# Transformer blocks with differential attention, retention, mLSTM and gated feed-forward layers

A Trainium2 kernel in Tile, and a series of changes to it. Each change is traced through the code, then its result is given.

The kernel works through a planned list of weight slabs; each half slab is loaded as `raw`, split into F32R `hi` and `lo` tiles, and multiplied on TensorE into PSUM. PSUM is shared by two tags of four banks each, `mm` mostly for the slab products and `aux` for most of the rest. Side work is hung on slabs with `at`: a PE hook issues its matmuls, and a post hook becomes a generator in `pending`. Every `slot()` advances each entry of `pending` by one step in list order, so a `yield` decides in which pass the rest of a post is issued. Waits between engines follow from the recorded reads and writes, and a tile takes its slot at its first write, once the accessors of the slot's former tile are done.

## The inputs

The reference program's inputs, by name, type and shape:

~~~text
x: float32 [1, 256, 1024]
p: float32 [1, 1, 256, 256]
g_mix: float32 [1, 1024]
w_in: float32 [1, 1024, 8192]
lam_q1: float32 [1, 64]
lam_k1: float32 [1, 64]
lam_q2: float32 [1, 64]
lam_k2: float32 [1, 64]
g_diff_sub: float32 [1, 128]
g_ret_sub: float32 [1, 4, 256]
w_branch_diff: float32 [1, 1024, 1024]
w_branch_ret: float32 [1, 1024, 1024]
w_out: float32 [1, 1024, 1024]
g_mlp: float32 [1, 1024]
w_ff1: float32 [1, 1024, 4096]
w_ff2: float32 [1, 4096, 1024]
g_ple: float32 [1, 1024]
w_ple_gate: float32 [1, 1024, 1024]
w_ple: float32 [1, 256, 1024]
g_final: float32 [1024]
l0_norm_mix_2: float32 [1024]
l0_mlstm_w_in_2: float32 [1024, 3080]
l0_mlstm_b_gates_2: float32 [8]
l0_mlstm_head_norm_2: float32 [4, 256]
l0_mlstm_w_out_2: float32 [1024, 1024]
l0_norm_ffn_2: float32 [1024]
l0_ffn_w_up_2: float32 [1024, 5632]
l0_ffn_conv_w_2: float32 [3, 5632]
l0_ffn_conv_b_2: float32 [5632]
l0_ffn_w_down_2: float32 [2816, 1024]
l1_norm_mix_2: float32 [1024]
l1_sconv_w_in_2: float32 [1024, 3072]
l1_sconv_conv_w_2: float32 [3, 1024]
l1_sconv_conv_b_2: float32 [1024]
l1_sconv_w_out_2: float32 [1024, 1024]
l1_norm_ffn_2: float32 [1024]
l1_ffn_w_up_2: float32 [1024, 5632]
l1_ffn_conv_w_2: float32 [3, 5632]
l1_ffn_conv_b_2: float32 [5632]
l1_ffn_w_down_2: float32 [2816, 1024]
final_norm_2: float32 [1024]
~~~

## The kernel

This version passes the check below. Parts that the changes do not touch are left out, as marked.

~~~python
import math
from contextlib import ExitStack
import numpy as np
import concourse.bass as bass
import concourse.tile as tile
from concourse import mybir
from concourse._compat import with_exitstack
F32 = mybir.dt.float32
F32R = mybir.dt.float32r
ACTF = mybir.ActivationFunctionType
ALU = mybir.AluOpType
AXX = mybir.AxisListType.X
P = 128
T = 256
D = 1024
EPS = 1e-6
LAM_INIT = 0.8 - 0.6 * math.exp(-0.3 * 0)
LNEXP = "natural_log_exp_and_others"
NBUF = 6
NRAW = 5
NWARM = 9
NRAWUP = 2
JOINT = (("q0", "k0"), ("wo0", "wo1"), ("f1_0", "f1_1"), ("pg0", "pg1"), ("mq0", "mk0"), ("mw0", "mw1"), ("ug0", "uv0"))
NUP = 2816 // 256
NPAR = 65 + 176 + 2
GAINS = [
# ... lines 27 to 32 left out
    def slab(name, w, k0, nk, cl):
        index[name] = len(slabs)
        slabs.append((name, w, k0, nk, cl))
# ... lines 36 to 87 left out
def block_kernel(ctx: ExitStack, tc: tile.TileContext, I, out):
    nc = tc.nc
    V, S, G, TE = nc.vector, nc.scalar, nc.gpsimd, nc.tensor
    const = ctx.enter_context(tc.tile_pool(name="const", bufs=1))
    wpool = ctx.enter_context(tc.tile_pool(name="w", bufs=3))
    big = ctx.enter_context(tc.tile_pool(name="big", bufs=11))
    work = ctx.enter_context(tc.tile_pool(name="work", bufs=2))
    psum = ctx.enter_context(tc.tile_pool(name="psum", bufs=4, space=bass.MemoryType.PSUM))
    def bigt(name, dt=F32, cols=2048):
        return big.tile([P, 2056], dt, tag="big", name=name)[:, 0:cols]
    def c8(t):
        return t.rearrange("p (c t) -> p c t", t=T)
    def mmbank(name):
        return psum.tile([P, 512], F32, tag="mm", name=name)
    def aux(name):
        return psum.tile([P, 512], F32, tag="aux", name=name)
    def wk(name, cols, tag=None, bufs=2, parts=P):
        return work.tile([parts, cols], F32, tag=tag or name, name=name, bufs=bufs)
    def b2(ap):
        return ap.unsqueeze(1).to_broadcast([P, 2, T])
    def pr(ap):
        return ap.rearrange("p (c t) -> p c t", c=2)
    slabs, index, order = _plan()
    NS = len(slabs)
# ... lines 112 to 116 left out
    def geometry(i):
        name, w, k0, nk, cl = slabs[i]
        return nk // 2, 64 if name == "mg" else 2048 // nk
    def dma_to(n):
        while state["dma"] < min(n, len(order)):
# ... lines 122 to 124 left out
            raw = wpool.tile([P, 1024], F32, tag="raw", name=f"raw_{name}_{s}", bufs=NRAW)
# ... lines 126 to 129 left out
    def high_to(n):
        while state["high"] < min(n, len(order)):
# ... lines 132 to 134 left out
            hi = wpool.tile([P, 1024], F32R, tag="hi", name=f"hi_{slabs[i][0]}_{s}", bufs=NBUF)
# ... lines 136 to 138 left out
    def split_to(n):
        while state["split"] < min(n, len(order)):
# ... lines 141 to 144 left out
            lo = wpool.tile([P, 1024], F32R, tag="lo", name=f"lo_{slabs[i][0]}_{s}", bufs=NBUF)
# ... lines 146 to 149 left out
    def advance(gen):
        try:
            next(gen)
            return True
        except StopIteration:
            return False
    def slot():
        high_to(state["done"] + NBUF)
        pending[:] = [(i, g) for i, g in pending if advance(g)]
        split_to(state["done"] + NBUF)
        while state["done"] < len(order) and order[state["done"]] in used:
            state["done"] += 1
    STAT = 10 ** 6
    def drain(upto=None):
        while True:
            now = [(i, g) for i, g in pending if upto is None or i <= upto]
            if not now:
                return
            for e in now:
                if not advance(e[1]):
                    pending.remove(e)
    def later(i, f):
        def gen():
            r = f()
            if r is not None:
                yield from r
        pending.append((i, gen()))
    def need(i, s):
        split_to(order.index((i, s)) + 1)
# ... lines 179 to 200 left out
    hooks_pe, hooks_post, hooks_mid = {}, {}, {}
    def at(name, pe=None, post=None, off=0, mid=False):
        i = index[name] + off
        if mid:
            hooks_mid.setdefault(i, []).append((pe, post))
            return
        if pe:
            hooks_pe.setdefault(i, []).append(pe)
        if post:
            hooks_post.setdefault(i, []).append(post)
# ... lines 211 to 236 left out
        def piece(s):
            for m in range(nm):
                pe_b(ps, i, xh, xl, range(4 * s, 4 * s + 4), m, s == 0 and m == 0, s == 1 and m == nm - 1)
# ... lines 240 to 244 left out
        def piece(s):
            for t in range(2):
                pe_a(ps, i, xh, xl, range(4 * s, 4 * s + 4), t, s == 0 and t == 0, s == 1 and t == 1)
        halves(i, piece)
        after(i, lambda: post(ps))
    def joint(names, xh, xl, stat_pe, stat_post, posts, early=None, wait=1):
        idx = [index[n] for n in names]
        pss = [mmbank(f"ps_{n}") for n in names]
        def stat():
            drain()
            stat_pe()
            stat_post()
        def tail():
            if early is None:
                stat()
            for i, ps, post in zip(idx, pss, posts):
                later(i, lambda ps=ps, post=post: post(ps))
            for i in idx:
                for f in hooks_post.pop(i, []):
                    later(i, f)
        for ks in (range(0, 4), range(4, 6), range(6, 8)):
            for i, ps in zip(idx, pss):
                need(i, ks[0] // 4)
                for m in range(2):
                    pe_b(ps, i, xh, xl, ks, m, ks[0] == 0 and m == 0, ks[0] == 6 and m == 1)
                if ks[0] != 4:
                    used.add((i, ks[0] // 4))
                if i == idx[1] and ks[0] == early:
                    stat()
                if ks[0] != 6 or i == idx[0]:
                    slot()
        for i in idx:
            if i in hooks_pe:
                for f in hooks_pe.pop(i):
                    f()
        if wait:
            slot()
            tails.append((idx[1] + wait, tail))
        else:
            slot()
            tail()
    with tc.manual_schedule():
# ... lines 287 to 289 left out
        par = const.tile([P, NPAR], F32, name="par")
        nc.scalar.dma_start(out=par[:, 0:8], in_=I["par"][:, 0:8])
        first = [wpool.tile([P, 1024], F32, tag="raw", name=f"raw_{n}", bufs=NRAW) for n in range(4)]
# ... lines 293 to 300 left out
        ones = const.tile([P, P], F32, name="ones")
        V.memset(ones, 1.0 / D)
        epst = const.tile([P, 1], F32, name="epst")
        V.memset(epst, EPS)
        warm = aux("warm")
        for _ in range(NWARM):
            TE.matmul(warm[:, 0:P], lhsT=ones, rhs=ones, start=True, stop=True)
        ident = const.tile([P, P], F32, name="ident")
        nc.gpsimd.dma_start(out=ident, in_=I["c_ident"])
        lamt = wk("lamt", 768, tag="lg")[:, 0:T].rearrange("p (j d) -> p j d", j=4)
        cD = bigt("cD")
        maskT = const.tile([P, 384], F32, name="maskT")
        def newton(v, y0, w, name, out_t=None, parts=P, eps=EPS):
# ... lines 314 to 316 left out
            V.tensor_scalar(out=t, in0=t, scalar1=-0.5, scalar2=1.5, op0=ALU.mult, op1=ALU.add)
            r = out_t if out_t is not None else wk(f"nr_{name}", w, tag=f"nr{w}", parts=parts, bufs=1 if w == T else 2)
            V.tensor_tensor(out=r, in0=t, in1=y0, op=ALU.mult)
            return r
        def rs_act(v, w, name, parts=P):
            y0 = wk(f"y0_{name}", w, tag=f"y0{w}", parts=parts)
            S.activation(y0, v, ACTF.Ln, bias=epst[0:parts, :])
            S.activation(y0, y0, ACTF.Exp, scale=-0.5)
            return y0
# ... lines 326 to 328 left out
        def gcol(n, c=0):
            return par[:, goff[n] + c:goff[n] + c + 1]
        sqt = {}
        def sq_new(key):
            sqt[key] = wk(f"sqa_{key}", 512, tag="sqb" if key == "n5" else "sqa", bufs=1)
        def sq_add(key, src, j, scale=None):
            dst = sqt[key] if j == 0 else wk(f"sq_{key}_{j}", 512, tag="sq512", bufs=2)
            if scale is None:
                S.activation(dst, src, ACTF.Square)
            else:
                for c in range(2):
                    S.activation(dst[:, c * T:(c + 1) * T], src[:, c, :], ACTF.Square, scale=scale(2 * j + c))
            if j:
                V.tensor_tensor(out=sqt[key], in0=sqt[key], in1=dst, op=ALU.add)
            if j == 3:
                s = wk(f"sqs_{key}", T, tag="ssb" if key == "n5" else "ssa", bufs=1)
                V.tensor_tensor(out=s, in0=sqt[key][:, 0:T], in1=sqt[key][:, T:512], op=ALU.add)
                sqt[key] = s
        def split_gain(src, hv, lv, j, g, cs=(0, 1)):
            for c in cs:
                S.activation(hv[:, 2 * j + c, :], src[:, c, :], ACTF.Copy, scale=g(2 * j + c))
            for c in cs:
                V.scalar_tensor_tensor(out=lv[:, 2 * j + c, :], in0=src[:, c, :], scalar=g(2 * j + c),
                                       in1=hv[:, 2 * j + c, :].bitcast(F32), op0=ALU.mult, op1=ALU.subtract)
        def split_plain(src, hv, lv):
            S.activation(hv, src, ACTF.Copy)
            yield
            V.tensor_tensor(out=lv, in0=src, in1=hv.bitcast(F32), op=ALU.subtract)
        r1 = wk("r1", T, bufs=1)
        r1q = wk("r1q", T, bufs=1)
        r1c = wk("r1c", 2, bufs=1)
        lam = wk("lam", 1, bufs=1)
        def x_split(j, cs=(0, 1)):
            split_gain(xT[:, 2 * j:2 * j + 2, :], hhv, hlv, j, lambda c: gcol("g_mix", c), cs)
        sq_new("n1")
        for n in range(4):
            for tag, dt, d in (("hi", F32R, hi_t), ("lo", F32R, lo_t)):
                t = wpool.tile([P, 1024], dt, tag=tag, name=f"{tag}_{n}", bufs=NBUF)
                d[order[n]] = t.rearrange("p (k n) -> p k n", k=4)
        def first_split(n, ks):
            rv, hv, lv = first[n].rearrange("p (k n) -> p k n", k=4)[:, ks, :], hi_t[order[n]][:, ks, :], lo_t[order[n]][:, ks, :]
            S.activation(hv, rv, ACTF.Copy)
            V.tensor_tensor(out=lv, in0=rv, in1=hv.bitcast(F32), op=ALU.subtract)
        for k in range(2):
            x_split(0, (k,))
# ... lines 374 to 384 left out
        def r1_pe():
            pv = aux("pv_n1")
            TE.matmul(pv[:, 0:T], lhsT=ones, rhs=sqt["n1"], start=True, stop=True)
            store["pv1"] = pv
        def r1_post():
            pv = store.pop("pv1")
            y0 = rs_act(pv[:, 0:T], T, "n1")
            newton(pv[:, 0:T], y0, T, "n1", r1)
            V.tensor_scalar(out=r1q, in0=r1, scalar1=0.125, scalar2=None, op0=ALU.mult)
        def col_pe(key, r):
            def f():
                pc = aux(f"pc_{key}")
                for t in range(2):
                    TE.transpose(pc[:, t * P:(t + 1) * P], r[:, t * P:(t + 1) * P], ident)
                store[key] = pc
            return f
        def col_post(key, rc):
            def f():
                pc = store.pop(key)
                V.tensor_copy(rc, pc[:, 0:T].rearrange("p (t n) -> p t n", n=P)[:, :, 0])
            return f
        qt, kt = {}, {}
        def post_q(j):
            def f(ps):
                qt[j] = wk(f"qt{j}", 512, tag="qt", bufs=2)
                V.tensor_tensor(out=pr(qt[j]), in0=pr(ps), in1=b2(r1q), op=ALU.mult)
            return f
        def post_k(j):
            def f(ps):
                kt[j] = wk(f"kt{j}", 512, tag="kt", bufs=3)
                V.tensor_tensor(out=pr(kt[j]), in0=pr(ps), in1=b2(r1), op=ALU.mult)
            return f
        def post_tok(dst, j, rc):
            def f(ps):
                for t in range(2):
                    S.activation(dst[:, t, j * T:(j + 1) * T], ps[:, t * T:(t + 1) * T], ACTF.Copy, scale=rc[:, t:t + 1])
            return f
        def post_tok_split(dh, dl, j, rc, o):
            def f(ps):
                for t in range(2):
                    S.activation(dh[:, t, o:o + T], ps[:, t * T:(t + 1) * T], ACTF.Copy, scale=rc[:, t:t + 1])
                yield
                for t in range(2):
                    V.scalar_tensor_tensor(out=dl[:, t, o:o + T], in0=ps[:, t * T:(t + 1) * T], scalar=rc[:, t:t + 1],
                                           in1=dh[:, t, o:o + T].bitcast(F32), op0=ALU.mult, op1=ALU.subtract)
            return f
        def weighed(ps, w, name):
            s_ = wk(f"w_{name}", 384, tag="a")
            V.tensor_tensor(out=s_, in0=ps[:, 0:384], in1=w, op=ALU.mult)
            sp = work.tile([P, 768], F32R, tag="lg", name=f"ws_{name}", bufs=2)
            S.activation(sp[:, 0:384], s_, ACTF.Copy)
            V.tensor_tensor(out=sp[:, 384:768], in0=s_, in1=sp[:, 0:384].bitcast(F32), op=ALU.subtract)
            return sp
        def mix(o, sp, blocks):
            for q, (c, vh, vl) in enumerate(blocks):
                h_, l_ = sp[:, c:c + P], sp[:, 384 + c:384 + c + P]
                TE.matmul(o, lhsT=h_, rhs=vh, start=q == 0, stop=False)
                TE.matmul(o, lhsT=l_, rhs=vh, start=False, stop=False)
                TE.matmul(o, lhsT=h_, rhs=vl, start=False, stop=q == len(blocks) - 1)
        def post_scaled(dst, j, r):
            def f(ps):
                V.tensor_tensor(out=dst[:, 2 * j:2 * j + 2, :], in0=pr(ps), in1=b2(r), op=ALU.mult)
            return f
        def lam_calc():
            pl = wk("pl", T, tag="nt256", bufs=1)[:, 0:64]
            sl_ = wk("sl", 2, bufs=1)
            for j in range(2):
                V.tensor_tensor(out=pl, in0=lamt[:, 2 * j, :], in1=lamt[:, 2 * j + 1, :], op=ALU.mult)
                V.tensor_reduce(out=sl_[:, j:j + 1], in_=pl, op=ALU.add, axis=AXX)
            S.activation(sl_, sl_, ACTF.Exp)
            V.tensor_tensor(out=lam, in0=sl_[:, 0:1], in1=sl_[:, 1:2], op=ALU.subtract)
            V.tensor_scalar(out=lam, in0=lam, scalar1=LAM_INIT, scalar2=None, op0=ALU.add)
            gd = wk("gd", 1, bufs=1)
            V.tensor_scalar(out=gd, in0=gcol("g_diff_sub"), scalar1=1.0 - LAM_INIT, scalar2=None, op0=ALU.mult)
            store["gd"] = gd
        va = bigt("va").rearrange("p (t n) -> p t n", t=2)
        yah, yal = bigt("yah", F32R), bigt("yal", F32R)
        yahv, yalv = c8(yah), c8(yal)
        def attention(h, base):
            st = {}
            slope = 2.0 ** (-8.0 * (h + 1) / 8)
            def s0_pe():
                q, k = qt[h // 2], kt[h // 2]
                c0 = (h % 2) * T
                st["sc"] = [aux(f"sc{h}_{c}") for c in range(2)]
                for o, n, qo in ((0, T, P), (T, P, 0)):
                    for c in range(2):
                        r = slice(64 * c, 64 * c + 64)
                        TE.matmul(st["sc"][c][:, o:o + n], lhsT=q[r, c0 + qo:c0 + qo + P], rhs=k[r, c0:c0 + n],
                                  start=True, stop=True)
            def s0_post():
                lg = wk(f"lg{h}", 768, tag="lg", bufs=2).rearrange("p (c n) -> p c n", c=2)
# ... lines 477 to 479 left out
                nm = wk(f"nm{h}", 4, tag="nm")
                V.tensor_reduce(out=nm[:, 0:2], in_=lg[:, :, 0:T], op=ALU.max, axis=AXX, negate=True)
                V.tensor_reduce(out=nm[:, 2:4], in_=lg[:, :, T:384], op=ALU.max, axis=AXX, negate=True)
                del st["sc"]
                yield
                sm = wk(f"sm{h}", 4, tag="sm")
                for b, sl in ((0, slice(0, T)), (2, slice(T, 384))):
                    for c in range(2):
                        S.activation(lg[:, c, sl], lg[:, c, sl], ACTF.Exp, bias=nm[:, b + c:b + c + 1],
                                     accum_out=sm[:, b + c:b + c + 1])
                st["lg"], st["sm"] = lg, sm
            def s0b_post():
# ... lines 492 to 494 left out
                a = wk(f"a{h}", 384, tag="a")
                for b, sl in ((0, slice(0, T)), (2, slice(T, 384))):
                    V.tensor_scalar(out=lg[:, 1, sl], in0=lg[:, 1, sl], scalar1=sm[:, b + 1:b + 2], scalar2=None, op0=ALU.mult)
                    V.scalar_tensor_tensor(out=a[:, sl], in0=lg[:, 0, sl], scalar=sm[:, b:b + 1], in1=lg[:, 1, sl],
                                           op0=ALU.mult, op1=ALU.subtract)
                st["a"] = a
            def s1_pe():
                a = st.pop("a")
                pa = aux(f"pa{h}")
                TE.transpose(pa[:, 0:P], a[:, T:384], ident)
                TE.transpose(pa[:, P:T], a[:, 0:P], ident)
                TE.transpose(pa[:, T:384], a[:, P:T], ident)
                st["pa"] = pa
            def s1_post():
                at_ = wk(f"aT{h}", 384, tag="aT")
                S.copy(at_, st.pop("pa")[:, 0:384])
                st["aT"] = at_
            def s2_pe():
                at_ = st.pop("aT")
                py = aux(f"py{h}")
                hs = slice(h * P, (h + 1) * P)
                TE.matmul(py[:, 0:P], lhsT=at_[:, 0:P], rhs=va[:, 0, hs], start=True, stop=True)
                TE.matmul(py[:, P:T], lhsT=at_[:, P:T], rhs=va[:, 0, hs], start=True, stop=False)
                TE.matmul(py[:, P:T], lhsT=at_[:, T:384], rhs=va[:, 1, hs], start=False, stop=True)
                st["py"] = py
            def s2_post():
                py = st.pop("py")
                y = wk(f"ya{h}", T, tag="ya")
                S.copy(y, py[:, 0:T])
                ss = wk(f"ass{h}", 2, tag="ss2")
                jk = wk(f"ysq{h}", T, tag="ysq")
                for t in range(2):
                    ts = slice(t * P, (t + 1) * P)
                    S.activation(jk[:, ts], py[:, ts], ACTF.Square, scale=P ** -0.5, accum_out=ss[:, t:t + 1])
                y0 = rs_act(ss, 2, f"a{h}")
                yield
# ... lines 531 to 535 left out
            def s3_pe():
                y = st.pop("y")
                pt = aux(f"pyt{h}")
                for t in range(2):
                    ts = slice(t * P, (t + 1) * P)
                    TE.transpose(pt[:, ts], y[:, ts], ident)
                st["pt"] = pt
            def s3_post():
                pt = st.pop("pt")
                S.activation(yahv[:, h, :], pt[:, 0:T], ACTF.Copy, scale=store["gd"])
                yield
                V.scalar_tensor_tensor(out=yalv[:, h, :], in0=pt[:, 0:T], scalar=store["gd"],
                                       in1=yahv[:, h, :].bitcast(F32), op0=ALU.mult, op1=ALU.subtract)
            at("q0", s0_pe, s0_post, base)
            at("q0", None, s0b_post, base + 1)
# ... lines 551 to 555 left out
        def retention(h, base):
            st = {}
            def r0_pe():
                ps = aux(f"rs{h}")
                TE.matmul(ps[:, 0:T], lhsT=krt[:, h, 0:P], rhs=qrt[:, h, :], start=True, stop=True)
                TE.matmul(ps[:, T:384], lhsT=krt[:, h, P:T], rhs=qrt[:, h, P:T], start=True, stop=True)
                st["ps"] = ps
            def r0_post():
                st["s"] = weighed(st.pop("ps"), cD[:, 384 * (h + 1):384 * (h + 2)], f"r{h}")
            def r1_pe_():
                s_ = st.pop("s")
                py = aux(f"ry{h}")
                hs = slice(h * T, (h + 1) * T)
                mix(py[:, 0:T], s_, [(0, vrh[:, 0, hs], vrl[:, 0, hs])])
                mix(py[:, T:512], s_, [(P, vrh[:, 0, hs], vrl[:, 0, hs]), (T, vrh[:, 1, hs], vrl[:, 1, hs])])
                st["py"] = py
            def r1_post_():
                py = pr(st.pop("py"))
                ss = wk(f"rss{h}", 2, tag="ss2")
                jk = wk(f"rsq{h}", T, tag="ysq")
                S.copy(yn[:, :, h * T:(h + 1) * T], py)
                for t in range(2):
                    S.activation(jk, py[:, t, :], ACTF.Square, scale=T ** -0.5, accum_out=ss[:, t:t + 1])
                y0 = rs_act(ss, 2, f"r{h}")
                yield
# ... lines 581 to 585 left out
        at("va1", None, lam_calc)
        i, ps0 = index["q0"], [mmbank(f"ps_{n}") for n in ("q0", "k0")]
        for c in range(4):
            for j in range(2):
# ... lines 590 to 594 left out
        def r1_tail():
            drain()
            r1_pe()
            r1_post()
            for j, post in enumerate((post_q(0), post_k(0))):
                later(i, lambda j=j, post=post: post(ps0[j]))
# ... lines 601 to 604 left out
        def r1c_tail():
            col_pe("c1", r1)()
            later(i, col_post("c1", r1c))
            later(i, lambda: post_tok(va, 0, r1c)(store.pop("va0")))
# ... lines 609 to 628 left out
        def silu_gr():
            for t in range(2):
                S.activation(gr[:, t, :], gr[:, t, :], ACTF.Silu)
        def gate_tok(y, j, c, gate):
            hs = slice(j * T, (j + 1) * T)
            for t in range(2):
                V.scalar_tensor_tensor(out=y[:, t, hs], in0=y[:, t, hs], scalar=c[:, 2 * j + t:2 * j + t + 1],
                                       in1=gate[:, t, hs], op0=ALU.mult, op1=ALU.mult)
        def turn_pe(y, j, key):
            pt = aux(f"tu_{key}{j}")
            for d in range(2):
                for t in range(2):
                    TE.transpose(pt[:, d * T + t * P:d * T + (t + 1) * P], y[:, t, j * T + d * P:j * T + (d + 1) * P], ident)
            store[f"tu_{key}{j}"] = pr(pt)
        def turn_post(hv, lv, j, key, g):
            split_gain(store.pop(f"tu_{key}{j}"), hv, lv, j, lambda c: gcol(g, c))
        def yr_alloc():
            store["yrh"], store["yrl"] = c8(bigt("yrh", F32R)), c8(bigt("yrl", F32R))
        def sig(dst, js):
            def f():
                for j in js:
                    S.activation(dst[:, 2 * j:2 * j + 2, :], dst[:, 2 * j:2 * j + 2, :], ACTF.Sigmoid)
            return f
# ... lines 652 to 673 left out
        def post_wd(j):
            def f(ps):
                mx[j] = wk(f"mx{j}", 768, tag="lg")[:, 0:512]
                V.tensor_tensor(out=pr(mx[j]), in0=pr(ps), in1=ga[:, 2 * j:2 * j + 2, :], op=ALU.mult)
            return f
# ... lines 679 to 692 left out
        def nop():
            return None
# ... lines 695 to 713 left out
        def r2_pe_():
            pv = aux("pv_n2")
            TE.matmul(pv[:, 0:T], lhsT=ones, rhs=sqt["n2"], start=True, stop=True)
            store["pv2"] = pv
# ... lines 718 to 741 left out
        for j in range(2, 16):
            step_b(f"f1_{j}", h2h, h2l, post_f1(j))
        pn = wk("pn", 512, tag="qt")
        nc.sync.dma_start(out=pn, in_=I["p_cols"])
        pTh, pTl = (pr(work.tile([P, 512], F32R, tag="kt", name=n, bufs=3)) for n in ("pTh", "pTl"))
# ... lines 747 to 750 left out
        for j in range(4):
            ps = mmbank(f"ps_f2_{j}")
            for kg in range(4):
                i = index[f"f2_{j}_{kg}"]
                def piece(s):
                    for m in range(2):
                        pe_b(ps, i, ah[kg], al[kg], range(4 * s, 4 * s + 4), m, kg == 0 and s == 0 and m == 0,
                             kg == 3 and s == 1 and m == 1)
                halves(i, piece)
                after(i, *([lambda j=j, ps=ps: post_res("n3", j, h3h, h3l, "g_ple", r2)(ps)] if kg == 3 else []))
        pw = c8(bigt("pw"))
        r3 = wk("r3", T, tag="r1q", bufs=1)
# ... lines 763 to 765 left out
        for j in range(4):
            ps = mmbank(f"ps_wp{j}")
            for m in range(2):
                o = ps[:, m * T:(m + 1) * T]
                sl = slice((2 * j + m) * P, (2 * j + m + 1) * P)
                for k in range(2):
                    hv, lv = hi_t[i, k], lo_t[i, k]
                    TE.matmul(o, lhsT=hv[:, 0, sl], rhs=pTh[:, k, :], start=k == 0, stop=False)
                    TE.matmul(o, lhsT=hv[:, 0, sl], rhs=pTl[:, k, :], start=False, stop=False)
                    TE.matmul(o, lhsT=lv[:, 0, sl], rhs=pTh[:, k, :], start=False, stop=k == 1)
            later(i, lambda j=j, ps=ps: S.copy(pw[:, 2 * j:2 * j + 2, :], pr(ps)) and None)
            if j == 1:
                slot()
# ... lines 779 to 781 left out
        def r3_pe():
            pv = aux("pv_n3")
            TE.matmul(pv[:, 0:T], lhsT=ones, rhs=sqt["n3"], start=True, stop=True)
            store["pv3"] = pv
        def r3_post():
            pv = store.pop("pv3")
            y0 = rs_act(pv[:, 0:T], T, "n3")
            newton(pv[:, 0:T], y0, T, "n3", r3)
# ... lines 790 to 820 left out
        def r4_pe():
            pv = aux("pv_n4")
            TE.matmul(pv[:, 0:T], lhsT=ones, rhs=sqt["n4"], start=True, stop=True)
            TE.matmul(pv[:, T:512], lhsT=ones, rhs=sqt["n5"], start=True, stop=True)
            store["pv4"] = pv
        def r4_post():
# ... lines 827 to 837 left out
            store["m4"] = m4
        def r4_late():
            m4 = store.pop("m4")
            y0 = rs_act(m4, T, "n4")
            yield
            newton(m4, y0, T, "n4", r4)
        gt = {}
        def post_mg(ps):
            gi = wk("gi", 384, tag="aT")[0:4, 0:T]
            gf = wk("gf", 384, tag="aT")[0:4, 0:T]
            V.tensor_tensor(out=gi, in0=ps[0:4, 0:T], in1=rr[0:4, :], op=ALU.mult)
            V.tensor_tensor(out=gf, in0=ps[32:36, 0:T], in1=rr[32:36, :], op=ALU.mult)
            V.tensor_scalar(out=gi, in0=gi, scalar1=par[0:4, goff["gates"]:goff["gates"] + 1], scalar2=None, op0=ALU.add)
            V.tensor_scalar(out=gf, in0=gf, scalar1=par[0:4, goff["gates"] + 1:goff["gates"] + 2], scalar2=None, op0=ALU.add)
            l = wk("gl", 512, tag="qt")[0:4, 0:T]
            yield
            S.activation(l, gf, ACTF.Abs)
            S.activation(l, l, ACTF.Exp, scale=-1.0)
            S.activation(l, l, ACTF.Ln, bias=1.0)
            gt["gi"], gt["gf"], gt["l"] = gi, gf, l
        def gates2():
            gi, gf, l = gt.pop("gi"), gt.pop("gf"), gt.pop("l")
            V.scalar_tensor_tensor(out=l, in0=gf, scalar=0.0, in1=l, op0=ALU.min, op1=ALU.subtract)
            ones4 = wk("ones4", T, tag="ya")[0:4, :]
            V.memset(ones4, 1.0)
            bc = gf
            V.tensor_tensor_scan(out=bc, data0=ones4, data1=l, initial=0.0, op0=ALU.mult, op1=ALU.add)
            a = gi
            V.tensor_tensor(out=a, in0=gi, in1=bc, op=ALU.subtract)
            me = wk("me", 512, tag="kt", bufs=3)[0:4, :]
            V.tensor_tensor_scan(out=me[:, 0:T], data0=a, data1=a, initial=0.0, op0=ALU.max, op1=ALU.max)
            V.scalar_tensor_tensor(out=l, in0=bc, scalar=-1.0, in1=me[:, 0:T], op0=ALU.mult, op1=ALU.subtract)
            S.activation(me[:, T:512], l, ACTF.Exp)
            mp = work.tile([P, 512], F32R, tag="qt", name="mp", bufs=2)[0:4, :]
            S.activation(mp[:, 0:T], me[:, 0:T], ACTF.Copy)
            V.tensor_tensor(out=mp[:, T:512], in0=me[:, 0:T], in1=mp[:, 0:T].bitcast(F32), op=ALU.subtract)
            gt["a"], gt["me"], gt["mp"] = a, me, mp
        def gates3_pe():
            pa = aux("pa_g")
            for t in range(2):
                for q, src in enumerate((gt["a"], gt["me"][:, T:512])):
                    TE.transpose(pa[:, 8 * q + 4 * t:8 * q + 4 * t + 4], src[:, t * P:(t + 1) * P], ident[0:4, 0:4])
            gt["pa"] = pa
        def gates3_post():
            ac = wk("acol", 16, bufs=1)
            V.tensor_copy(ac, gt.pop("pa")[:, 0:16])
            gt["ac"] = ac
        dm = bigt("dm").rearrange("p (h n) -> p h n", h=4)
        pick = const.tile([P, 512], F32R, name="pick")[0:4, :]
        S.activation(pick.rearrange("p (h n) -> p h n", h=4), ident[0:4, 0:4].unsqueeze(2).to_broadcast([4, 4, P]), ACTF.Copy)
        def decay_pe(j):
            pm = aux(f"mm{j}")
            for c in range(2):
                h = 2 * j + c
                sel = pick[:, h * P:(h + 1) * P]
                TE.matmul(pm[:, c * T:(c + 1) * T], lhsT=sel, rhs=gt["mp"][:, 0:T], start=True, stop=False)
                TE.matmul(pm[:, c * T:(c + 1) * T], lhsT=sel, rhs=gt["mp"][:, T:512], start=False, stop=True)
            gt[f"pm{j}"] = pm
        def decay_post(j):
            pm, ac = gt.pop(f"pm{j}"), gt["ac"]
            for c in range(2):
                h = 2 * j + c
                for o, n, q, a in ((0, T, 0, ac[:, h:h + 1]), (T, P, P, ac[:, 4 + h:5 + h])):
                    V.scalar_tensor_tensor(out=dm[:, h, o:o + n], in0=pm[:, c * T + q:c * T + q + n], scalar=a,
                                           in1=maskT[:, o:o + n], op0=ALU.subtract, op1=ALU.max)
            yield
            d = dm[:, 2 * j:2 * j + 2, 0:384]
            S.activation(d, d, ACTF.Exp, scale=-1.0)
        mqk = bigt("mqk")
        mqt, mkt = c8(mqk)[:, 0:4, :], c8(mqk)[:, 4:8, :]
        mvh, mvl = (bigt(n, F32R, cols=2056).rearrange("p (t n) -> p t n", t=2) for n in ("mvh", "mvl"))
        for c in range(2):
            cs = slice(514 * c + T, 514 * c + T + 2)
            S.activation(mvh[:, :, cs], ident[:, 0:4].rearrange("p (t n) -> p t n", t=2), ACTF.Copy, scale=0.0, bias=1.0)
            S.activation(mvl[:, :, cs], ident[:, 0:4].rearrange("p (t n) -> p t n", t=2), ACTF.Copy, scale=0.0)
        hn = bigt("hn").rearrange("p (t n) -> p t n", t=2)
        mc = wk("mc", 8, bufs=1)
        def mlstm(h, n0, n1):
            st = {}
            va_, dc = ((0, T), (2, 0))[h % 2]
            def h0_pe():
                ps = aux(f"ms{h}")
                TE.matmul(ps[:, 0:T], lhsT=mkt[:, h, 0:P], rhs=mqt[:, h, :], start=True, stop=True)
                TE.matmul(ps[:, T:384], lhsT=mkt[:, h, P:T], rhs=mqt[:, h, P:T], start=True, stop=True)
                st["ps"] = ps
            def h0_post():
                if h == 0:
                    yield
                st["d"] = weighed(st.pop("ps"), dm[:, h, 0:384], f"m{h}")
            def h1_pe():
                d = st.pop("d")
                vs = slice(514 * (h // 2) + T * (h % 2), 514 * (h // 2) + T * (h % 2) + 258)
                py = [(mmbank if h == 1 and t == 1 else aux)(f"my{h}_{t}") for t in range(2)]
                mix(py[0][:, 0:258], d, [(0, mvh[:, 0, vs], mvl[:, 0, vs])])
                mix(py[1][:, 0:258], d, [(P, mvh[:, 0, vs], mvl[:, 0, vs]), (T, mvh[:, 1, vs], mvl[:, 1, vs])])
                st["py"] = py
            def h1_post():
                py, ac = st.pop("py"), gt["ac"]
                ss = wk(f"mss{h}", 2, tag="ss2")
                q = wk(f"mq{h}", 2, tag="q2")
                jk = wk(f"msq{h}", T, tag="ysq")
                for t in range(2):
                    v = py[t][:, va_:va_ + T]
                    S.copy(hn[:, t, h * T:(h + 1) * T], v)
                    S.activation(jk, v, ACTF.Square, scale=T ** -0.5, accum_out=ss[:, t:t + 1])
                    S.activation(q[:, t:t + 1], py[t][:, dc:dc + 1], ACTF.Abs)
                yield
                eb = ac[:, 8:16].rearrange("p (t h) -> p t h", h=4)[:, :, h]
                V.tensor_tensor(out=q, in0=q, in1=eb, op=ALU.max)
                V.reciprocal(out=q, in_=q)
                v = wk(f"mvv{h}", 2, tag="v2")
                V.tensor_tensor(out=v, in0=q, in1=q, op=ALU.mult)
                V.tensor_tensor(out=v, in0=ss, in1=v, op=ALU.mult)
                y0 = rs_act(v, 2, f"m{h}")
                yield
                rs = newton(v, y0, 2, f"m{h}")
                V.tensor_tensor(out=mc[:, 2 * h:2 * h + 2], in0=q, in1=rs, op=ALU.mult)
            at(n0, h0_pe, h0_post)
            at(n1, h1_pe, h1_post)
        def xnorm():
            for c in range(8):
                V.scalar_tensor_tensor(out=xT[:, c, :], in0=xT[:, c, :], scalar=gcol("g_final", c), in1=r4,
                                       op0=ALU.mult, op1=ALU.mult)
        at("mk1", col_pe("c5", rr))
        at("mk1", col_post("c5", rrc))
        at("mq1", None, gates2)
        at("mv0", gates3_pe, gates3_post)
        at("mv1", None, r4_late)
        for j, n in enumerate(("mv1", "mv1")):
            at(n, lambda j=j: decay_pe(j), lambda j=j: decay_post(j))
        mlstm(0, "mv1", "mv3")
        mlstm(2, "mv3", "mo0")
        mlstm(1, "mv2", "mv3")
        mlstm(3, "mv3", "mo0")
        at("mo1", None, xnorm)
        drain(STAT - 1)
        joint(["mq0", "mk0"], h4h, h4l, r4_pe, r4_post, [post_scaled(mqt, 0, rrq), post_scaled(mkt, 0, rr)])
        step_b("mg", h4h, h4l, post_mg)
        step_b("mq1", h4h, h4l, post_scaled(mqt, 1, rrq))
        step_b("mk1", h4h, h4l, post_scaled(mkt, 1, rr))
        for j in range(4):
            step_a(f"mv{j}", h4h, h4l, post_tok_split(mvh, mvl, j, rrc, 514 * (j // 2) + 258 * (j % 2)))
        og = bigt("og").rearrange("p (t n) -> p t n", t=2)
        hsh, hsl = c8(bigt("hsh", F32R)), c8(bigt("hsl", F32R))
        def post_mo(j):
            def f(ps):
                for t in range(2):
                    S.activation(og[:, t, j * T:(j + 1) * T], ps[:, t * T:(t + 1) * T], ACTF.Copy if j < 2 else ACTF.Sigmoid,
                                 scale=rrc[:, t:t + 1])
                if j == 3:
                    S.preload_act_table_set(LNEXP)
            return f
        def og01():
            for t in range(2):
                S.activation(og[:, t, 0:512], og[:, t, 0:512], ACTF.Sigmoid)
        at("mo1", None, og01)
        for j, n in ((0, "mo1"), (1, "mo1"), (2, "mo2")):
            at(n, None, lambda j=j: gate_tok(hn, j, mc, og))
            at("mo3", lambda j=j: turn_pe(hn, j, "m"), lambda j=j: turn_post(hsh, hsl, j, "m", "l0_mlstm_head_norm_2"), mid=j < 2)
        at("mo3", None, lambda: gate_tok(hn, 3, mc, og))
        for j in range(4):
            step_a(f"mo{j}", h4h, h4l, post_mo(j))
# ... lines 1000 to 1007 left out
        def r6_pe():
            pv = aux("pv_n6")
            TE.matmul(pv[:, 0:T], lhsT=ones, rhs=sqt["n6"], start=True, stop=True)
            store["pv6"] = pv
        cvt = par[:, goff["conv"]:goff["conv"] + 176]
        def r6_post():
            pv = store.pop("pv6")
            y0 = rs_act(pv[:, 0:T], T, "n6")
            newton(pv[:, 0:T], y0, T, "n6", r6)
            for j in range(4):
                later(0, lambda j=j: h7_split(j))
# ... lines 1019 to 1032 left out
        def conv(ps, c0, s, name):
            y = pr(ring[:, s % 4, :])
            u = pr(ps)
            if s < 2 * NRAWUP:
                u = pr(wk(f"u_{name}", 512, tag="qt"))
                V.tensor_tensor(out=u, in0=pr(ps), in1=b2(r6), op=ALU.mult)
                yield
# ... lines 1040 to 1051 left out
            def f(ps):
                yield from conv(ps, 2 * j, 2 * j, f"g{j}")
                y = ug[j] = pr(ring[:, (2 * j) % 4, :])
                S.activation(y, y, ACTF.Silu)
                if j == NUP - 1:
                    S.preload_act_table_set(LNEXP)
# ... lines 1058 to 1070 left out
        def xtok_pe(t, n):
            def f():
                pt = aux(f"xt{t}{n}")
                for c in range(4):
                    TE.transpose(pt[:, c * P:(c + 1) * P], xT[:, 4 * n + c, t * P:(t + 1) * P], ident)
                store[f"xt{t}{n}"] = pt
            return f
        def xtok_post(t, n):
            def f():
                S.copy(xtok[:, t, n * 512:(n + 1) * 512], store.pop(f"xt{t}{n}"))
            return f
# ... lines 1082 to 1085 left out
        for j in range(1, NUP):
            if j == NRAWUP:
                drain(0)
            hv, lv = (h6h, h6l) if j < NRAWUP else (h7h, h7l)
            step_b(f"ug{j}", hv, lv, post_ug(j))
            step_b(f"uv{j}", hv, lv, post_uv(j))
        gfb = bigt("gfb")[:, 0:D]
        nc.gpsimd.dma_start(out=gfb, in_=I["final_norm_2"].partition_broadcast(P))
        cuts = {0: ((0, 512), (512, 1024)), 1: ((0, 512), (512, 768), (768, 1024))}
        acc = {(t, c): (mmbank if c[0] == 768 else aux)(f"acc{t}_{c[0]}") for t in range(2) for c in cuts[t]}
        NK = 22
        LATE = 4
        def pe_down(i, s, t, c):
# ... lines 1099 to 1103 left out
            o = acc[t, c][:, 0:c[1] - c[0]]
            TE.matmul(o, lhsT=gh[b][:, r, ts], rhs=hv[:, 0, ns], start=k == 0, stop=False)
            TE.matmul(o, lhsT=gl[b][:, r, ts], rhs=hv[:, 0, ns], start=False, stop=False)
            TE.matmul(o, lhsT=gh[b][:, r, ts], rhs=lv[:, 0, ns], start=False, stop=k == NK - 1)
        tail = [(index["dn0"] + k // 2, k % 2) for k in range(NK)]
        for i, s in tail[:NK - LATE]:
# ... lines 1110 to 1123 left out
        def summed(t, q):
            c0, c1 = cuts[t][q]
            xs = xtok[:, t, c0:c1]
            V.tensor_tensor(out=xs, in0=acc[t, (c0, c1)][:, 0:c1 - c0], in1=xs, op=ALU.add)
            jk = wk(f"fj{t}{q}", 512, tag="sq512", bufs=2)
            S.activation(jk[:, 0:c1 - c0], xs, ACTF.Square, scale=1.0 / 32.0, accum_out=fs[:, 3 * t + q:3 * t + q + 1])
        def total(t, q):
            f = fs[:, 3 * t + q:3 * t + q + 1]
            V.scalar_tensor_tensor(out=f, in0=fs[:, 3 * t + q - 1:3 * t + q], scalar=EPS if q == 1 else 0.0, in1=f,
                                   op0=ALU.add, op1=ALU.add)
            return f
        def gained(t, n):
            xs = xtok[:, t, n * 512:(n + 1) * 512]
            V.tensor_tensor(out=xs, in0=xs, in1=gfb[:, n * 512:(n + 1) * 512], op=ALU.mult)
        def rough(v, t):
            y0 = wk(f"fy{t}", 1)
            S.activation(y0, v, ACTF.Ln)
            S.activation(y0, y0, ACTF.Exp, scale=-0.5)
            return y0
        def refined(v, y0, t):
            r = wk(f"fr{t}", 1)
            V.tensor_scalar(out=r, in0=y0, scalar1=y0, scalar2=v, op0=ALU.mult, op1=ALU.mult)
            V.tensor_scalar(out=r, in0=r, scalar1=-0.5, scalar2=1.5, op0=ALU.mult, op1=ALU.add)
            V.tensor_tensor(out=r, in0=r, in1=y0, op=ALU.mult)
            return r
        def scaled_act(t, n, r):
            ns = slice(n * 512, (n + 1) * 512)
            S.activation(xtok[:, t, ns], xtok[:, t, ns], ACTF.Copy, scale=r)
            nc.sync.dma_start(out=out[0, t * P:(t + 1) * P, ns], in_=xtok[:, t, ns])
        def scaled_dve(t, n, r):
            ns = slice(n * 512, (n + 1) * 512)
            V.tensor_scalar(out=xtok[:, t, ns], in0=xtok[:, t, ns], scalar1=r, scalar2=None, op0=ALU.mult)
            nc.sync.dma_start(out=out[0, t * P:(t + 1) * P, ns], in_=xtok[:, t, ns])
# ... lines 1157 to 1198 left out
def _columns(a):
    return np.asarray(a).reshape(-1, P).T
# ... lines 1201 to 1229 left out
def kernel(**inputs):
# ... lines 1231 to 1234 left out
    for name, a in (_packed(inputs) | _constants()).items():
        a = np.ascontiguousarray(a)
        arrays[f"in_{name}_dram"] = a
        args[name] = nc.dram_tensor(f"in_{name}_dram", a.shape, mybir.dt.from_np(a.dtype), kind="ExternalInput").ap()
    out = nc.dram_tensor("out_0_dram", (1, T, D), F32, kind="ExternalOutput").ap()
# ... lines 1240 to 1244 left out
~~~

## The check

Each version is built for the chip and then run in the instruction-level simulator with its race detector on. The run must end, and the outputs must be finite and agree with the reference within bounds. A version can fail by a data race (a PSUM bank conflict among them), a semaphore race, a deadlock, NaN or inf, wrong values, a read of memory that it has not written, or a refusal by the build. The simulator fills memory that was never written with NaN and refuses most reads of bytes that still belong to an earlier tile. Tile gives a tile its slot at its first write; tiles of one tag take their slots in the order in which the code first writes them, while other ready work may be reordered; a deadlock over slots is found when the kernel is built.

## Change 1, to the kernel above

~~~diff
--- before.py
+++ after.py
@@ -432,12 +432,13 @@
             s_ = wk(f"w_{name}", 384, tag="a")
             V.tensor_tensor(out=s_, in0=ps[:, 0:384], in1=w, op=ALU.mult)
             sp = work.tile([P, 768], F32R, tag="lg", name=f"ws_{name}", bufs=2)
-            S.activation(sp[:, 0:384], s_, ACTF.Copy)
-            V.tensor_tensor(out=sp[:, 384:768], in0=s_, in1=sp[:, 0:384].bitcast(F32), op=ALU.subtract)
-            return sp
+            sh, sl = sp[:, 0:384], sp[:, 384:768]
+            S.activation(sh, s_, ACTF.Copy)
+            V.tensor_tensor(out=sl, in0=s_, in1=sh.bitcast(F32), op=ALU.subtract)
+            return sh, sl
         def mix(o, sp, blocks):
             for q, (c, vh, vl) in enumerate(blocks):
-                h_, l_ = sp[:, c:c + P], sp[:, 384 + c:384 + c + P]
+                h_, l_ = sp[0][:, c:c + P], sp[1][:, c:c + P]
                 TE.matmul(o, lhsT=h_, rhs=vh, start=q == 0, stop=False)
                 TE.matmul(o, lhsT=l_, rhs=vh, start=False, stop=False)
                 TE.matmul(o, lhsT=h_, rhs=vl, start=False, stop=q == len(blocks) - 1)
@@ -921,13 +922,13 @@
                 TE.matmul(ps[:, T:384], lhsT=mkt[:, h, P:T], rhs=mqt[:, h, P:T], start=True, stop=True)
                 st["ps"] = ps
             def h0_post():
-                if h == 0:
+                if h < 2:
                     yield
                 st["d"] = weighed(st.pop("ps"), dm[:, h, 0:384], f"m{h}")
             def h1_pe():
                 d = st.pop("d")
                 vs = slice(514 * (h // 2) + T * (h % 2), 514 * (h // 2) + T * (h % 2) + 258)
-                py = [(mmbank if h == 1 and t == 1 else aux)(f"my{h}_{t}") for t in range(2)]
+                py = [aux(f"my{h}_{t}") for t in range(2)]
                 mix(py[0][:, 0:258], d, [(0, mvh[:, 0, vs], mvl[:, 0, vs])])
                 mix(py[1][:, 0:258], d, [(P, mvh[:, 0, vs], mvl[:, 0, vs]), (T, mvh[:, 1, vs], mvl[:, 1, vs])])
                 st["py"] = py
@@ -962,13 +963,13 @@
         at("mk1", col_post("c5", rrc))
         at("mq1", None, gates2)
         at("mv0", gates3_pe, gates3_post)
-        at("mv1", None, r4_late)
+        at("mo0", None, r4_late)
         for j, n in enumerate(("mv1", "mv1")):
             at(n, lambda j=j: decay_pe(j), lambda j=j: decay_post(j))
         mlstm(0, "mv1", "mv3")
         mlstm(2, "mv3", "mo0")
-        mlstm(1, "mv2", "mv3")
         mlstm(3, "mv3", "mo0")
+        mlstm(1, "mv1", "mv3")
         at("mo1", None, xnorm)
         drain(STAT - 1)
         joint(["mq0", "mk0"], h4h, h4l, r4_pe, r4_post, [post_scaled(mqt, 0, rrq), post_scaled(mkt, 0, rr)])
~~~

The change makes `weighed` return two views, moves head 1's scores to `mv1` with a `yield` before its `weighed`, puts all `my` tiles in `aux`, reorders `mlstm(3)` and `mlstm(1)`, and moves `r4_late` to `mo0`. Two things are to be checked: whether every `aux` tile first written at `mv1` and `mv3` gets a released slot, and whether `weighed` for head 1 reads `dm` after its `Exp`.

The hooks of `mv1` write `mm0`, `mm1`, `ms0` and `ms1`, four tiles for four `aux` slots. The older `pa_g` is emptied by `V.tensor_copy(ac, gt.pop("pa")[:, 0:16])`, which needs only the transposes of `mv0`. At `mv3` the order is `my0_0`, `my0_1`, `ms2`, `ms3`, `my1_0`, `my1_1`. The first four take the slots of `mm0`, `mm1`, `ms0`, `ms1`, read by `decay_post` and `weighed`. The last two wait at most for head 0's `h1_post`, whose reads need, of the matmuls hooked at `mv3`, only head 0's `mix`, issued earlier. The Trainium skill (PSUM — Partial Sum Buffer) calls ScalarE's queue strict FIFO; those reads stand ahead of the `Copy` into `ws_m3`, which waits for head 1's `mix`. No circle forms.

The posts of `mv1` stand as `decay_post(0)`, `decay_post(1)`, head 0, head 1. In the first pass the decays write `dm` and yield, and `h < 2` makes both heads yield. The second pass issues both `Exp` calls, then both `weighed` calls. Head 1 therefore reads `dm[:, 1, 0:384]` behind its `Exp`. `r4_late`, now at `mo0`, enters `pending` a slab ahead of `xnorm`, so its `newton` still writes `r4` first.

Verdict: it passes the check.

Result: the version passed the check.

## Change 2, on top of change 1

~~~diff
--- before.py
+++ after.py
@@ -922,7 +922,7 @@
                 TE.matmul(ps[:, T:384], lhsT=mkt[:, h, P:T], rhs=mqt[:, h, P:T], start=True, stop=True)
                 st["ps"] = ps
             def h0_post():
-                if h < 2:
+                if h == 0:
                     yield
                 st["d"] = weighed(st.pop("ps"), dm[:, h, 0:384], f"m{h}")
             def h1_pe():
~~~

The change narrows the condition in `h0_post` from `h < 2` to `h == 0`, so that head 1 calls `weighed` without yielding first. Two things are to be checked: whether the `Exp` in `decay_post(0)` is issued before `weighed` reads `dm[:, 1, 0:384]`, and whether the tags `a` and `lg` free their two slots in the order in which the heads now write them.

`decay_post(0)` writes `pm` minus `a`, raised to `maskT` by `op1=ALU.max`, into `dm`, yields, and issues `S.activation(d, d, ACTF.Exp, scale=-1.0)` in its second step. Head 1's `h0_post` stands behind it among the posts of `mv1`, and `slot` gives each entry one step per pass. With `h == 0` head 1 has no yield, so its `weighed` is issued in the first pass. Its read of `dm[:, 1, 0:384]` waits for the raw write; `Exp` is the later writer.

`w_m1` and `ws_m1` are now written before `w_m0` and `ws_m0`, two tiles for two slots in each tag. `ws_m3` then waits for head 1's `mix`, whose `my` slots wait at most for head 0's reads; these stand ahead of `ws_m3` on ScalarE. No circle forms.

Head 1's scores are thus multiplied by exponents instead of weights. Where a key follows its query, the factor is the fill of `maskT` that `Exp` should turn into 0. `mix` sums it into `my1_0`: query rows 0 to 126 have such a key, row 127 has none. `h1_post` copies and squares `py[0][:, 2:258]`. The fill stands in lines left out; at the size usual for a mask, such as 1e30, its square is beyond F32, and those rows leave the finite range.

Verdict: it produces NaN or inf.

Result: the version produced NaN or inf.

~~~text
NonfiniteError: dt.float32@my1_0_6815_set+2:[[512, 128], [1, 256]]_acted has 32512 nonfinite elements, 99.21875%
~~~

## Change 3, to the kernel above

~~~diff
--- before.py
+++ after.py
@@ -868,10 +868,7 @@
             V.tensor_tensor_scan(out=me[:, 0:T], data0=a, data1=a, initial=0.0, op0=ALU.max, op1=ALU.max)
             V.scalar_tensor_tensor(out=l, in0=bc, scalar=-1.0, in1=me[:, 0:T], op0=ALU.mult, op1=ALU.subtract)
             S.activation(me[:, T:512], l, ACTF.Exp)
-            mp = work.tile([P, 512], F32R, tag="qt", name="mp", bufs=2)[0:4, :]
-            S.activation(mp[:, 0:T], me[:, 0:T], ACTF.Copy)
-            V.tensor_tensor(out=mp[:, T:512], in0=me[:, 0:T], in1=mp[:, 0:T].bitcast(F32), op=ALU.subtract)
-            gt["a"], gt["me"], gt["mp"] = a, me, mp
+            gt["a"], gt["me"] = a, me
         def gates3_pe():
             pa = aux("pa_g")
             for t in range(2):
@@ -883,15 +880,11 @@
             V.tensor_copy(ac, gt.pop("pa")[:, 0:16])
             gt["ac"] = ac
         dm = bigt("dm").rearrange("p (h n) -> p h n", h=4)
-        pick = const.tile([P, 512], F32R, name="pick")[0:4, :]
-        S.activation(pick.rearrange("p (h n) -> p h n", h=4), ident[0:4, 0:4].unsqueeze(2).to_broadcast([4, 4, P]), ACTF.Copy)
         def decay_pe(j):
             pm = aux(f"mm{j}")
             for c in range(2):
                 h = 2 * j + c
-                sel = pick[:, h * P:(h + 1) * P]
-                TE.matmul(pm[:, c * T:(c + 1) * T], lhsT=sel, rhs=gt["mp"][:, 0:T], start=True, stop=False)
-                TE.matmul(pm[:, c * T:(c + 1) * T], lhsT=sel, rhs=gt["mp"][:, T:512], start=False, stop=True)
+                TE.matmul(pm[:, c * T:(c + 1) * T], lhsT=ident[0:4, h:h + 1].to_broadcast([4, P]), rhs=gt["me"][:, 0:T], start=True, stop=True)
             gt[f"pm{j}"] = pm
         def decay_post(j):
             pm, ac = gt.pop(f"pm{j}"), gt["ac"]
@@ -927,7 +920,7 @@
             def h1_pe():
                 d = st.pop("d")
                 vs = slice(514 * (h // 2) + T * (h % 2), 514 * (h // 2) + T * (h % 2) + 258)
-                py = [(mmbank if h == 1 and t == 1 else aux)(f"my{h}_{t}") for t in range(2)]
+                py = [aux(f"my{h}_{t}") for t in range(2)]
                 mix(py[0][:, 0:258], d, [(0, mvh[:, 0, vs], mvl[:, 0, vs])])
                 mix(py[1][:, 0:258], d, [(P, mvh[:, 0, vs], mvl[:, 0, vs]), (T, mvh[:, 1, vs], mvl[:, 1, vs])])
                 st["py"] = py
~~~

The change drops `mp` and `pick`, forms `pm` with one F32 matmul of a broadcast `ident` column against `gt["me"]`, and takes both `my` tiles of head 1 from `aux`. Two things are to be checked: whether `me` keeps its `kt` slot and its values until `decay_pe` has read them, and whether each `aux` tile written at `mv3` gets a slot whose readers can finish.

In `gates2` the scan writes `me[:, 0:T]`, and the `Exp` after it writes only `me[:, T:512]`. `gates3_pe` reads the right half, and `decay_pe` reads the left half through `gt["me"]`. These reads are recorded accessors, so the `kt` slot is released only after them, and no printed line rewrites the left half. Column `h` of `ident[0:4, ...]` is 1 in row `h` alone, so each matmul puts row `h` of `me` on 128 partitions. Both halves of `pm` lie in one bank; the Trainium skill (PSUM — Partial Sum Buffer) says a starting matmul clears written bits, not data, so the first half stays.

At `mv3` the `aux` order is `my0_0`, `my0_1`, `ms2`, `my1_0`, `my1_1`, `ms3`. The first four take the slots of `mm0`, `mm1`, `ms0`, `ms1`, whose readers are `decay_post` and the `weighed` calls hooked at `mv1` and `mv2`. `my1_1` and `ms3` wait at most for the slots of `my0_0` and `my0_1`. Head 0's `h1_post` reads these on ScalarE and, of the matmuls hooked at `mv3`, needs only head 0's `mix`, already issued, so every wait ends.

Verdict: it passes the check.

Result: the version passed the check.

## Change 4, to the kernel above

~~~diff
--- before.py
+++ after.py
@@ -889,9 +889,7 @@
             pm = aux(f"mm{j}")
             for c in range(2):
                 h = 2 * j + c
-                sel = pick[:, h * P:(h + 1) * P]
-                TE.matmul(pm[:, c * T:(c + 1) * T], lhsT=sel, rhs=gt["mp"][:, 0:T], start=True, stop=False)
-                TE.matmul(pm[:, c * T:(c + 1) * T], lhsT=sel, rhs=gt["mp"][:, T:512], start=False, stop=True)
+                TE.matmul(pm[:, c * T:(c + 1) * T], lhsT=ident[0:4, h:h + 1].to_broadcast([4, P]), rhs=gt["me"][:, 0:T], start=True, stop=True)
             gt[f"pm{j}"] = pm
         def decay_post(j):
             pm, ac = gt.pop(f"pm{j}"), gt["ac"]
@@ -927,7 +925,7 @@
             def h1_pe():
                 d = st.pop("d")
                 vs = slice(514 * (h // 2) + T * (h % 2), 514 * (h // 2) + T * (h % 2) + 258)
-                py = [(mmbank if h == 1 and t == 1 else aux)(f"my{h}_{t}") for t in range(2)]
+                py = [aux(f"my{h}_{t}") for t in range(2)]
                 mix(py[0][:, 0:258], d, [(0, mvh[:, 0, vs], mvl[:, 0, vs])])
                 mix(py[1][:, 0:258], d, [(P, mvh[:, 0, vs], mvl[:, 0, vs]), (T, mvh[:, 1, vs], mvl[:, 1, vs])])
                 st["py"] = py
@@ -962,13 +960,13 @@
         at("mk1", col_post("c5", rrc))
         at("mq1", None, gates2)
         at("mv0", gates3_pe, gates3_post)
-        at("mv1", None, r4_late)
+        at("mo0", None, r4_late)
         for j, n in enumerate(("mv1", "mv1")):
             at(n, lambda j=j: decay_pe(j), lambda j=j: decay_post(j))
         mlstm(0, "mv1", "mv3")
         mlstm(2, "mv3", "mo0")
+        mlstm(3, "mv3", "mo0")
         mlstm(1, "mv2", "mv3")
-        mlstm(3, "mv3", "mo0")
         at("mo1", None, xnorm)
         drain(STAT - 1)
         joint(["mq0", "mk0"], h4h, h4l, r4_pe, r4_post, [post_scaled(mqt, 0, rrq), post_scaled(mkt, 0, rr)])
~~~

The change forms `pm` from a broadcast `ident` column and `gt["me"]`, takes all `my` tiles from `aux`, moves `r4_late` to `mo0`, and registers `mlstm(3)` before `mlstm(1)`. Two things are to be checked: whether `r4` is complete before `xnorm` reads it, and whether the six `aux` tiles written at `mv3` can pass through four slots without a circular wait.

`r4_late` has two steps: `rs_act` up to its `yield`, then `newton(m4, y0, T, "n4", r4)`, which writes `r4`. Its input `m4` stays in `store` until then; the lines that make it are left out. `r4_late` is hooked at `mo0` and `xnorm` at `mo1`, so its entry enters `pending` a slab earlier and stands ahead. `slot` advances entries in list order, and the whole slab `mo1` is worked through between the two; one pass there is enough to put `newton` before `xnorm`. The `in1=r4` read is then ordered behind the write by its dependency.

At `mv3` the `aux` order is `my0_0`, `my0_1`, `ms2`, `ms3`, `my1_0`, `my1_1`. Before it came `mm0`, `mm1`, `ms0` at `mv1` and `ms1` at `mv2`, so the first four reuse exactly these, after `decay_post` and `weighed` have read them. The last two wait at most for the slots of `my0_0` and `my0_1`. Their readers are `S.copy`, `Square` and `Abs` in head 0's `h1_post`, which need, of the matmuls hooked at `mv3`, only head 0's `mix`, issued earlier on TensorE. The `Copy` into `ws_m3` needs head 1's `mix`, but it stands behind those reads on ScalarE. The waits form a chain without a circle.

Verdict: it passes the check.

Result: the version passed the check.

## Change 5, on top of change 3

~~~diff
--- before.py
+++ after.py
@@ -960,8 +960,8 @@
             at(n, lambda j=j: decay_pe(j), lambda j=j: decay_post(j))
         mlstm(0, "mv1", "mv3")
         mlstm(2, "mv3", "mo0")
-        mlstm(1, "mv2", "mv3")
         mlstm(3, "mv3", "mo0")
+        mlstm(1, "mv1", "mv3")
         at("mo1", None, xnorm)
         drain(STAT - 1)
         joint(["mq0", "mk0"], h4h, h4l, r4_pe, r4_post, [post_scaled(mqt, 0, rrq), post_scaled(mkt, 0, rr)])
~~~

The change registers `mlstm(3)` before `mlstm(1)` and moves head 1's score matmuls and `h0_post` from `mv2` to `mv1`. Two things are to be checked: whether the `aux` tiles of `decay_pe` and of heads 0 and 1 at `mv1` all get slots, and whether `weighed` for head 1 reads `dm[:, 1, 0:384]` after the `Exp` of `decay_post(0)`.

The PE hooks of `mv1` write `mm0`, `mm1`, `ms0` and `ms1`: four `aux` tiles for four slots. Of the tiles they displace, `pa_g` is read by `V.tensor_copy(ac, gt.pop("pa")[:, 0:16])`, hooked at `mv0`, which needs no matmul of `mv1`. All four get slots.

The posts of `mv1` are, in order, `r4_late`, `decay_post(0)`, `decay_post(1)`, head 0 and head 1. On the first pass of `slot` each decay writes `dm` with `op0=ALU.subtract, op1=ALU.max` and yields. Head 0 yields under `if h == 0:`. Head 1 does not yield, and calls `weighed` in that same pass. The `Exp` of `decay_post(0)` is issued on the second pass, so the multiply for head 1 is ordered after the raw write and before the `Exp`.

Its factor is therefore the difference itself, and the fill of `maskT` wherever a key follows its query, which `Exp` with `scale=-1.0` was meant to erase. `mix` adds that into every query row of `my1_0` but the last of its 128. `h1_post` of head 1 then reads `py[0][:, 2:258]` and squares it; with a fill of the usual mask size, which the printed lines do not show, these rows are not finite.

Verdict: it produces NaN or inf.

Result: the version produced NaN or inf.

~~~text
NonfiniteError: dt.float32@my1_0_6814_set+2:[[512, 128], [1, 256]]_acted has 32512 nonfinite elements, 99.21875%
~~~

## Change 6, on top of change 1

~~~diff
--- before.py
+++ after.py
@@ -890,9 +890,7 @@
             pm = aux(f"mm{j}")
             for c in range(2):
                 h = 2 * j + c
-                sel = pick[:, h * P:(h + 1) * P]
-                TE.matmul(pm[:, c * T:(c + 1) * T], lhsT=sel, rhs=gt["mp"][:, 0:T], start=True, stop=False)
-                TE.matmul(pm[:, c * T:(c + 1) * T], lhsT=sel, rhs=gt["mp"][:, T:512], start=False, stop=True)
+                TE.matmul(pm[:, c * T:(c + 1) * T], lhsT=ident[0:4, h:h + 1].to_broadcast([4, P]), rhs=gt["me"][:, 0:T], start=True, stop=True)
             gt[f"pm{j}"] = pm
         def decay_post(j):
             pm, ac = gt.pop(f"pm{j}"), gt["ac"]
@@ -922,7 +920,7 @@
                 TE.matmul(ps[:, T:384], lhsT=mkt[:, h, P:T], rhs=mqt[:, h, P:T], start=True, stop=True)
                 st["ps"] = ps
             def h0_post():
-                if h < 2:
+                if h == 0:
                     yield
                 st["d"] = weighed(st.pop("ps"), dm[:, h, 0:384], f"m{h}")
             def h1_pe():
~~~

The change forms `pm` with one F32 matmul of a broadcast `ident` column against `gt["me"]`, and makes `h0_post` yield for head 0 alone. Two things are to be checked: whether `gt["me"]` still holds the running maximum when `decay_pe` reads it, and whether head 1's `weighed` reads `dm[:, 1, 0:384]` only after `decay_post(0)` has applied its `Exp`.

`me[:, 0:T]` is written once, by the maximum scan in `gates2`; the next write to the tile is the `Exp` into `me[:, T:512]`. The `mp` lines only read it. `decay_pe` reads `gt["me"][:, 0:T]` as a recorded accessor, so its `kt` slot is held until then. The column `ident[0:4, h:h + 1]` picks row `h`, and `pm` is the running maximum on all partitions. This place holds.

`decay_post(0)` stores `pm` minus `a`, bounded below by `maskT`, into `dm` and then meets its `yield`; its `Exp` is its second step. Head 1's `h0_post` is queued at `mv1` too, behind it. Under `if h == 0:` head 1 no longer yields, so the first pass of `slot` issues the raw write and then head 1's `weighed`, and only the second pass issues the `Exp`.

`dm[:, 1, 0:384]` is thus read unexponentiated, with the fill of `maskT` where a key follows its query. `mix` spreads it over query rows 0 to 126 of `my1_0`. With a fill of the usual mask size, which the printed lines do not show, the `Square` of `py[0][:, 2:258]` in `h1_post` leaves the finite range in those rows.

Verdict: it produces NaN or inf.

Result: the version produced NaN or inf.

~~~text
NonfiniteError: dt.float32@my1_0_6811_set+2:[[512, 128], [1, 256]]_acted has 32512 nonfinite elements, 99.21875%
~~~
